# A change to a kernel

A Trainium2 kernel in raw Bass. Each change is traced through the code before it is run; then its result is given, and at the end why.

## The inputs

From the reference program:

~~~python
D_MODEL = 1024
BATCH = 1
SEQ = 512
DEPTH = 1
MEM_LEN = 256
POOL_WINDOWS = (2, 4, 8, 16)
POOL_GROUPS = 4
POOL_GROUP_DIM = D_MODEL // 8
POOL_DIM = POOL_GROUPS * POOL_GROUP_DIM
MLA_HEADS = 8
QK_NOPE_DIM = 128
QK_ROPE_DIM = 64
V_HEAD_DIM = 128
Q_LORA_RANK = 384
KV_LORA_RANK = 256
MLA_V_DIM = MLA_HEADS * V_HEAD_DIM
ROPE_THETA = 10000.0
Q_BLOCK = 128
XATTN_HEADS = 4
XATTN_HEAD_DIM = 128
XATTN_DIM = XATTN_HEADS * XATTN_HEAD_DIM
N_BRANCHES = 3
IN_SPLIT_SIZES = (POOL_DIM, Q_LORA_RANK, KV_LORA_RANK, QK_ROPE_DIM, XATTN_DIM, N_BRANCHES * D_MODEL)
D_IN = sum(IN_SPLIT_SIZES)
N_GROUPS = 4
EXPERTS_PER_GROUP = 8
N_EXPERTS = N_GROUPS * EXPERTS_PER_GROUP
TOP_K = 2
D_EXPERT = D_MODEL // 4
MOE_BLOCK = 128
RMS_EPS = 1e-6
NEG_INF = -1e30
DEPTH_2 = 2
HEAD_DIM = 64
A_Q_HEADS = 8
A_KV_HEADS = 2
WINDOW = 128
B_HEADS = 8
WIN_ROWS = 8
WIN_COLS = 16
QCOLS = 16
KCOLS = QCOLS + WIN_COLS
C_Q_HEADS = 8
C_KV_HEADS = 2
A_Q = A_Q_HEADS * HEAD_DIM
BRANCH_WIDTH = A_Q
def setup_inputs(seed=0):
    out = dict(first_inputs(seed))
    for name, value in second_inputs(seed + 1).items():
        if name != "x":
            out[name + "_2"] = value
    return out
def setup_inputs(seed=0):
    import zlib
    import numpy as np
    out = dict(_drawn_inputs(seed))
    spreads = {}
    factors = {'gate_b': 3.481,
     'q_norm_g': 3.494,
     'mem_norm_g': 3.924,
     'b_router_group': 5.914,
     'b_router_expert': 4.364,
     'ffn1_norm_2': 4.73,
     'mix_norm_2': 8.0,
     'sink_a_2': 8.0,
     'rpb_b_2': 6.037,
     'qnorm_c_2': 8.0,
     'knorm_c_2': 8.0,
     'ffn2_norm_2': 4.974,
     'final_norm_2': 2.728}
    for name, (base, spread) in spreads.items():
        noise = np.random.default_rng([zlib.crc32(name.encode()), seed]).standard_normal(out[name].shape)
        drawn = base * np.exp(spread * noise) if base else spread * noise
        out[name] = __import__('jax').numpy.asarray(drawn.astype(out[name].dtype))
    for name, factor in factors.items():
        out[name] = (out[name] * factor).astype(out[name].dtype)
    return out
~~~

## The kernel

This version passes the check below. Parts that the changes do not touch are left out, as marked.

~~~python
import math
from contextlib import ExitStack, contextmanager
import numpy as np
import concourse.bass as bass
from concourse import mybir
F32 = mybir.dt.float32
F32R = mybir.dt.float32r
I32 = mybir.dt.int32
ALU = mybir.AluOpType
ACT = mybir.ActivationFunctionType
AX = mybir.AxisListType
P = 128
D = 1024
DC = D // P
SEQ = 512
META = 16
L = SEQ + META
# ... lines 18 to 24 left out
WIN_COLS = 16
PANEL = 8
N_FF = 2816 // P
QUAD = 4
FAST_GROUPS = 2
PAIRS = DC // 2
FAST_UNITS = 2 * QUAD
LAST_UNITS = N_FF - FAST_GROUPS * FAST_UNITS
BLOCK = QUAD * P
# ... lines 34 to 42 left out
HID = 13
# ... lines 44 to 63 left out
G2 = {}
_at = 0
for _name, _n in (("mix", 8), ("ffn2", 8), ("next", 8), ("sink", 8), ("sink_meta", 2), ("qn", 1), ("kn", 1)):
    G2[_name] = _at
    _at += _n
N_G2 = _at
class Tally:
# ... lines 71 to 74 left out
    def now(self, name):
        value = self.n.get(name, 0)
        for register, per in self.open:
            if per.get(name, 0):
                value = register * per[name] + value
        return value
    def next(self, name, k=1):
        self.n[name] = self.n.get(name, 0) + k
        return self.now(name)
    def half(self, name, plus):
        value = (self.n.get(name, 0) + plus) // 2
        for register, per in self.open:
            value = register * (per[name] // 2) + value
        return value
# ... lines 89 to 93 left out
    def loop(self, eng, times, first=0, **per):
        per = {(("acc", int(k[3:])) if k.startswith("acc") else k): v for k, v in per.items()}
        assert per["panel"] % 2 == 0, "a loop's body takes panels from both slots alike"
        before = dict(self.n)
# ... lines 98 to 138 left out
    def __init__(self, M, scores, lo, hi, turns, values, scale, mode="plain", table=None, head=None,
                 opens=False, closes=False, to=None, sink=None):
        self.M, self.scores, self.lo, self.hi, self.turns, self.values = M, scores, lo, hi, turns, values
        self.scale, self.mode, self.table, self.head = scale, mode, table, head
# ... lines 143 to 145 left out
        self.bank, self.opens, self.acts, self.low, self.after = bank, opens, acts, low, after
PRODUCTS = [Product(0, True, 0, ("pool", 1), -3), Product(3, True, 1, ("pool", 2), 0), Product(2, True, 3, ("dve", 1), -1),
            Product(0, False, 2, ("dve", 2), 1), Product(1, True, 4, ("pool", 3), -2), Product(2, False, 5, ("pool", 4), 3),
            Product(3, False, 6, ("dve", 3), 2)]
A11, S1, S3, S2, A12, A22, S4 = range(7)
# ... lines 151 to 158 left out
        self.wide, self.slots, self.stride, self.tiles, self.scale = wide, slots, stride, tiles, scale
# ... lines 160 to 170 left out
def build(nc, mem, x, meta, positions, tables, g1, g2, tab, w8, w6, wp, wexp, y, rows_in, rows_out):
    ctx = ExitStack()
    def sb(name, shape, dt=F32):
        return ctx.enter_context(nc.sbuf_tensor(name, shape, dt))
    def sem(name):
        return ctx.enter_context(nc.semaphore(name))
    with ctx:
        X = sb("X", [P, DC, L])
        at = nc.sbuf_base
        h_hi = sb("h_hi", [P, DC, L], F32R)
        e_h_hi = nc.alloc_sbuf_tensor_at("e_h_hi", [P, 2 * W_COLS], F32, offset=at)
        at = nc.sbuf_base
        h_lo = sb("h_lo", [P, DC, L], F32R)
# ... lines 184 to 186 left out
        hid_hi = nc.alloc_sbuf_tensor_at("hid_hi", [P, HID, L], F32R, offset=at)
# ... lines 188 to 192 left out
        merged = sb("merged", [P, DC, L])
        raw = sb("raw", [P, 2, PANEL * P])
        at = nc.sbuf_base
        w_hi = sb("w_hi", [P, 2, PANEL * P], F32R)
        e_w_hi = nc.alloc_sbuf_tensor_at("e_w_hi", [P, W_COLS], F32, offset=at)
        at = nc.sbuf_base
        w_lo = sb("w_lo", [P, 2, PANEL * P], F32R)
# ... lines 200 to 202 left out
        kb = kv[:, 0:2 * L].rearrange("p (a c) -> p a c", a=2)
        vb = kv[:, 2 * L:].rearrange("p (a b c) -> p a b c", a=2, b=5)
        s_all = sb("s_all", [P, 4 * BANK])
        s_sb = s_all[:, 0:3 * 5 * P].rearrange("p (a c) -> p a c", c=5 * P)
        slots = s_all[:, 0:(AHEAD + 1) * BANK].rearrange("p (a c) -> p a c", c=BANK)
        at = nc.sbuf_base
        p_all = sb("p_all", [P, 2 * 2 * 3 * P])
        front_hi = nc.alloc_sbuf_tensor_at("front_hi", [P, 3 * BLOCK], F32R, offset=at)
        at_step = nc.alloc_sbuf_tensor_at("at_step", [P, 8, 2 * STEPS], F32R, offset=at + 4 * 1024)
        pT = p_all[:, 0:2 * 5 * P].rearrange("p (a b c) -> p a b c", a=2, b=5)
        t32 = sb("t32", [P, 3, L])
        cs = sb("cs", [P, 2, L])
        at = nc.sbuf_base
# ... lines 216 to 221 stand in the diff
        p2 = sb("p2", [P, N_G2])
        weigh = sb("weigh", [P, 2 * 2 + 2 * 2 + 3 * 2])
        sinks = sb("sinks", [P, 8 + 2 + 1])
        stat = sb("stat", [P, 2, AHEAD + 1])
        share = sb("share", [P, 2 * 4])
        q_root = sb("q_root", [P, 2 * 17])
        nought = sb("nought", [P, 1])
        ps = ctx.enter_context(nc.psum_tensor("ps", [P, 2 * N_ACC, BANK], F32))
# ... lines 230 to 252 left out
        layer_in = sem("layer_in")
# ... lines 254 to 259 left out
        acc_free = [sem(f"acc_free{i}") for i in range(N_ACC)]
        src_ready = sem("src_ready")
        squares = sem("squares")
        sums_ready = sem("sums_ready")
        normed_chunk = sem("normed_chunk")
        normed_hi = sem("normed_hi")
        h_ready = sem("h_ready")
# ... lines 267 to 296 left out
        s_four = sem("s_four")
        product_done = sem("product_done")
# ... lines 299 to 304 stand in the diff
        counts_ready = sem("counts_ready")
        rows_ready = sem("rows_ready")
# ... lines 307 to 340 left out
        def grouped_pairs(kind, meta=True):
# ... lines 342 to 344 left out
            for j in range(4):
                for i in range(4):
# ... lines 347 to 355 left out
                    pairs.append(Pair(
                        P, lambda h, j=j, i=i: qb[rows_of_head(h), j, META + P * i:META + P * (i + 1)],
                        keys, n + META, tiles,
                        lambda h, bank, i=i: ps[rows_of_head(h), bank, P * i:P * (i + 1)],
# ... lines 360 to 377 left out
        def blocked_pairs(meta=True):
            pairs = []
            for b in range(4):
                cols = slice(BLOCK_FROM[b], BLOCK_FROM[b] + KEY_COLS)
                table = lambda h, b=b: aux[:, h, TABLE_COLS * BLOCK_TYPE[b]:TABLE_COLS * (BLOCK_TYPE[b] + 1)]
                pairs.append(Pair(
# ... lines 384 to 386 left out
                    lambda h, bank, b=b: in_blocks(ps[rows_of_head(h), bank, :])[:, :, WIN_COLS * b:WIN_COLS * (b + 1)],
# ... lines 388 to 484 left out
        last_root = kb[:, 1, 0:SEQ]
        joint_sum = qb[:, 2, 0:SEQ]
        joint_gain, joint_weight = s_all[:, 448:448 + DC], sinks[:, 0:DC]
        def last_squares(c):
            return merged[:, c, :] if c else kb[:, 0, :]
        def squares_of(c):
            return s_sb[:, 2 * (c % 2), 0:L]
# ... lines 492 to 503 stand in the diff
            return flat(merged[:, 1:5, :])[:, 0:8 * m].rearrange("p (a c) -> p a c", c=m)
        block = ctx.enter_context(nc.Block())
        @block.tensor
        def _(pe):
# ... lines 508 to 520 left out
            def pair(hi, lo, j, n, at=0):
# ... lines 522 to 551 left out
            def h_all(n, at=0):
                return [h(k, n, at) for k in range(DC)]
# ... lines 554 to 566 left out
            def linear(n, acts, ready=None, b=None):
                if ready is None:
                    slot = T.n.get("panel", 0) % 2
                    panel_of = T.next("panel")
                    pe.wait_ge(hi_done, panel_of)
                    high_then_low(take(b), n, [w(slot, k) for k in range(len(acts))], acts, panel_of + 2)
                    return
                slot = panel()
                product(take(b), n, [w(slot, k) for k in range(len(acts))], acts, ready)
# ... lines 576 to 725 left out
            def normed():
# ... lines 727 to 951 left out
            def fast_pairs(n):
# ... lines 953 to 955 left out
                for p in range(PAIRS):
                    number = T.now("pair")
                    T.next("pair")
                    for i, one in enumerate(PRODUCTS):
                        if p == 0 and one.opens:
                            pe.wait_ge(acc_free[one.bank // 2], T.now(("acc", one.bank // 2)) + 1)
                        if p or one.after > 0:
                            pe.wait_ge(x_added, 7 * number + one.after)
# ... lines 964 to 989 left out
                        ins.then_inc(product_done, 1)
            def ffn(n=L):
                ready = normed()
                for g in range(FAST_GROUPS + 1):
                    def unit():
                        linear(n, h_all(n), None, 0)
                        linear(n, h_all(n), None, 1)
                    if g:
                        pe.wait_ge(x_added, 7 * T.now("pair") - 2)
                    linear(n, h_all(n), ready if g == 0 else None, 0)
                    if g == 0:
                        norm_sum(n, None, 2)
                    else:
# ... lines 1003 to 1012 stand in the diff
                with T.loop(pe, LAST_UNITS // 2 - 1, **LAST_IN):
                    unit()
                    unit()
                unit()
                def down(ready=None):
                    linear(n, [pair(hid_hi, hid_lo, k, n) for k in range(LAST_UNITS)], ready)
                with T.loop(pe, 3, first=2, **LAST_OUT):
                    down((hid_ready, base))
                    down()
                down()
                down()
# ... lines 1024 to 1097 left out
        def _(act):
            T = Tally()
            def split(m, count, width=PANEL):
                slot = m % 2
                act.wait_ge(raw_in[slot], 16 * count + 16)
                act.activation(w_hi[:, slot, 0:width * P], raw[:, slot, 0:width * P], ACT.Copy).then_inc(hi_done, 1)
            def full(b=None):
                b, k = T.acc(b)
                act.wait_ge(acc_full[b], k)
                return b, k
            def last_of_panel(b=None, then=PANEL):
                b, k = full(b)
                T.next("panel")
                split(T.n["panel"] + 1, T.half("panel", 1), then)
                return b, k
# ... lines 1113 to 1125 left out
            def attention(steps, kind, base=0):
                def exps(t):
# ... lines 1128 to 1133 left out
                    if s.mode == "plain":
                        act.activation(out, score_bank(t)[0:s.M, s.lo:s.hi], ACT.Exp, bias=top,
                                       scale=s.scale, accum_out=total).then_inc(acc_free[b], 1)
# ... lines 1137 to 1194 left out
            def merge(n, deep, branch=None):
                with T.loop(act, 2, **(MERGE8 if deep else MERGE4)) as i:
# ... lines 1197 to 1206 left out
                    for two in range(2):
                        if deep:
                            for one in range(2):
                                use = last_of_panel()
# ... lines 1211 to 1329 left out
            for t in range(4):
                first = picked[0][t]
                act.wait_ge(picked_in[t], 32)
                act.activation(first, first, ACT.Copy, scale=share[:, t:t + 1]).then_inc(weighed, 1)
            for one in range(2):
                split(PANELS_1 + one, PANELS_1 // 2)
            def high_part(d, n=L):
                act.wait_ge(normed_chunk, T.next("normed"))
                act.activation(h_hi[:, d, 0:n], t32[:, 2 * (d % 2), 0:n], ACT.Copy).then_inc(normed_hi, 1)
            def sum_root(n=L, b=None):
                b, k = full(b)
                act.activation(as_acc(t32[:, 1, 0:n], n), acc(b, n), ACT.Sqrt, scale=1.0 / D).then_inc(acc_free[b], 1)
            def pair_high(p, i):
                number = T.now("pair") + p
                if i in (A11, S1, S3, S2):
                    act.wait_ge(*{A11: (pair_in[p % 2], 16 * (number // 2 + 1)), S1: (s_one, number + 1),
                                  S3: (s_three, number + 1), S2: (s_two, number + 2)}[i])
                if i == S4:
                    act.wait_ge(s_four, number + 1)
                if i in s_banks:
                    src = s_banks[i]
                elif i == S1:
                    src = s_one_at
                else:
                    src = pair_raw(p, {A11: 0, A12: 1, A22: 3}[i])
                act.activation(hi_at(i), src, ACT.Copy).then_inc(pair_hi, 1)
            def fast_pairs():
                for p in range(PAIRS):
                    done = 7 * (T.now("pair") + p)
                    if p + 1 < PAIRS:
# ... lines 1360 to 1371 stand in the diff
                                   ACT.Copy).then_inc(v_hi, 1)
                for g in range(FAST_GROUPS + 1):
                    fast = g < FAST_GROUPS
                    units = FAST_UNITS if fast else LAST_UNITS
# ... lines 1376 to 1388 stand in the diff
                        act.activation(s_sb[:, j, 0:n], s_sb[:, j, 0:n], ACT.Silu).then_inc(silu_ready, 1)
                        if fast and closes:
                            full(1)
                            T.next("panel")
                        else:
                            last_of_panel(1, LAST_UNITS if closes else PANEL)
                        if fast:
                            m = n // 2
                            if u % 2 == 0:
                                fast_high(u // 2, m, 0, 2)
                            else:
# ... lines 1400 to 1417 stand in the diff
                    if kind != "b":
                        table_at = COLUMNS["cos_" + kind][0]
                        act.dma_start(flat(cs[:, :, :]), tables[:, table_at:table_at + 2 * L]).then_inc(table_in, 16)
                    if kind == "b":
                        with T.loop(act, 2, **(PAIRED_LOOP if meta else CLOSING_LOOP)) as g:
                            for c in range(2):
# ... lines 1424 to 1432 left out
                                act.activation(vb_flat[:, P * FIRST_TILE:P * (FIRST_TILE + 8)], acc_flat(b), ACT.Copy).then_inc(acc_free[b], 1)
                                paired_attention(blocked_pairs(meta), BLOCKED_B)
                    else:
                        def head_squares(c):
# ... lines 1437 to 1441 left out
                            act.activation(squares_of(c)[:, cols], v[:, cols], ACT.Square).then_inc(squares, 1)
                        def query_root(j):
# ... lines 1444 to 1447 left out
                            act.activation(q_root[:, 8 * j:8 * j + 8], ps[:, 2 * b, 0:8], ACT.Sqrt,
                                           bias=table("eps"), scale=1.0 / 64).then_inc(acc_free[b], 1)
# ... lines 1450 to 1472 left out
                            T.next("raw")
                        T.acc(ACC_O)
# ... lines 1475 to 1482 stand in the diff
                act.wait_ge(src_ready, T.next("src"))
                if b == 0:
                    act.dma_start(near, tables[0:64, COLUMNS["near"][0]:COLUMNS["near"][0] + COLUMNS["near"][1]])\
                       .then_inc(table_in, 16)
                for c in (2 * b, 2 * b + 1):
                    act.activation(last_squares(c), X[:, c, :], ACT.Square).then_inc(squares, 1)
                high_part(b)
            for c in range(N_ACC, DC):
                high_part(c)
            T.acc()
            b, k = full()
            root(b, last_root, SEQ, D)
            T.next("raw", 2 * MEM_LOOP["raw"] + 1 + MLA_PAIRS * MLA_LOOP["raw"])
# ... lines 1496 to 1505 stand in the diff
            T = Tally()
            def full(b=None):
                b, k = T.acc(b)
                ve.wait_ge(acc_full[b], k)
                return b, k
            def skip(b=None):
                return T.acc(b)
            def settle():
                ve.drain()
            def rows(ap, n):
                return as_acc(ap, n)
            def two_parts(hi, lo, value, signal):
                ve.tensor_scalar(hi, value, 1.0, None, ALU.mult)
                settle()
                ve.tensor_tensor(lo, value, hi.bitcast(F32), ALU.subtract).then_inc(signal, 1)
# ... lines 1521 to 1527 left out
            def p_of(gain, c):
                tile, at = gain
                return tile[:, at + c:at + c + 1]
# ... lines 1531 to 1537 left out
            def add_square(n, src):
                settle()
                tmp, total = t32[:, 1:2, 0:n], merged[:, 0:1, 0:n]
                ve.tensor_tensor(tmp, src, src, ALU.mult)
                settle()
                ve.tensor_tensor(total, total, tmp, ALU.add)
            def norm_of_summed(n, src, gain, write, layer=None):
                ve.drain().then_inc(sums_ready, 1)
# ... lines 1546 to 1603 left out
            def attention(steps, kind, base=0):
                def first(t):
# ... lines 1606 to 1620 left out
                def second(t):
# ... lines 1622 to 1634 left out
                def finish(s):
# ... lines 1636 to 1650 left out
            def paired_attention(pairs, shape, where, begun=None, later=None):
                scored, turned, exped, kept = T.now("p_scores"), T.now("p_turned"), T.now("p_exp"), T.now("p_spread")
                def first(t, h):
# ... lines 1654 to 1695 left out
                def finish(t):
# ... lines 1697 to 2089 left out
                ve.tensor_scalar(t32[:, 2 * (d % 2), 0:SEQ], x_seq(d), p_of((p1, G1["ffn"]), d), None, ALU.mult)\
# ... lines 2091 to 2135 left out
            for t in range(4):
                first, second = picked[0][t], picked[1][t]
                ve.wait_ge(weighed, t + 1)
                ve.scalar_tensor_tensor(first, second, share[:, 4 + t:5 + t], first, ALU.mult, ALU.add).then_inc(summed, 1)
            gained = {}
            def low_part(d, n=L):
# ... lines 2142 to 2156 stand in the diff
                number = T.now("pair") + p
                if i == S3:
                    ve.wait_ge(pair_in[p % 2], 16 * (number // 2 + 1))
                    ve.tensor_tensor(s_banks[S3], pair_raw(p, 0), pair_raw(p, 2), ALU.subtract).then_inc(s_three, 1)
                elif i == S2:
                    ve.wait_ge(s_one, number + 1)
                    ve.tensor_tensor(s_banks[S2], s_one_at, pair_raw(p, 0), ALU.subtract).then_inc(s_two, 1)
                else:
                    settle()
                    ve.tensor_tensor(s_banks[S4], pair_raw(p, 1), s_banks[S2], ALU.subtract).then_inc(s_four, 1)
# ... lines 2167 to 2222 stand in the diff
                      .then_inc(acc_free[b], 1)
                    settle()
                def fast_low(k, at, count):
                    ve.wait_ge(v_hi, T.next("v"))
# ... lines 2227 to 2235 stand in the diff
                        settle()
                        ve.tensor_tensor(v_all[:, 1, :], v_all[:, 7, :], v_all[:, 0, :], ALU.subtract).then_inc(v_ready, 1)
                        fast_low(k, 0, 2)
                        return
                    ve.tensor_tensor(v_all[:, 4:8:2, :], v, root, ALU.mult)
                    settle()
                    ve.tensor_tensor(v_all[:, 2:4, :], v_all[:, 6:7, :].to_broadcast([P, 2, m]), v_all[:, 1:8:6, :],
# ... lines 2243 to 2290 stand in the diff
                ve.tensor_scalar(sinks[:, 10:11], p2[:, G2["qn"]:G2["qn"] + 1], 64 ** -0.5, None, ALU.mult)
                settle()
                def blocks_first(ap):
                    return ap.rearrange("p (r b c) -> p b r c", b=4, c=WIN_COLS)
                for kind in "abc":
                    if kind == "b":
                        with T.loop(ve, 2, **(PAIRED_LOOP if meta else CLOSING_LOOP)) as g:
                            for c in range(2):
# ... lines 2299 to 2305 left out
                                ve.drain().then_inc(raw_q, 1)
# ... lines 2307 to 2322 left out
                                ve.drain().then_inc(q_ready, 1)
# ... lines 2324 to 2347 left out
                    if kind == "a":
                        use = full()
# ... lines 2350 to 2362 left out
                    else:
# ... lines 2364 to 2383 left out
                        ve.drain().then_inc(q_ready, 1)
# ... lines 2385 to 2392 left out
                    def values():
                        copy_values(ACC_O)
                        ve.drain().then_inc(q_ready, 1)
                    def last_queries():
# ... lines 2397 to 2406 left out
                        else:
                            ve.drain().then_inc(q_ready, 1)
                    paired_attention(grouped_pairs(kind, meta), GROUPED_A if kind == "a" else GROUPED_C, chunks, values,
                                     last_queries)
                    merge(n, False, False, kind == "c", at)
                settle()
# ... lines 2413 to 2419 stand in the diff
                ve.tensor_scalar(h[:, 0:META], X[:, c, 0:META], first_gain[:, c:c + 1], None, ALU.mult)
                ve.tensor_scalar(h[:, META:L], X[:, c, META:L], joint_gain[:, c:c + 1], None, ALU.mult).then_inc(normed_chunk, 1)
                gained[c] = T.next("normed")
            for b in range(N_ACC):
# ... lines 2424 to 2429 left out
                ve.drain().then_inc(src_ready, 1)
                if b < 2:
                    scaled_chunk(b)
            for c in range(DC):
# ... lines 2434 to 2437 left out
                if c == DC - 4:
                    b, k = full()
                    ve.tensor_scalar(joint_sum[0:rows_n, :], ps[0:rows_n, 2 * b, :], 1.0 / rows_n, None, ALU.mult)
                    ve.drain().then_inc(joint_ready, 1)
# ... lines 2442 to 2445 left out
                    ve.drain().then_inc(sums_ready, 1)
# ... lines 2447 to 2452 left out
            def scale_final(c):
                x_c = x_seq(c)
# ... lines 2455 to 2464 stand in the diff
                ve.scalar_tensor_tensor(merged[:, c, 0:SEQ], v, g, r, ALU.mult, ALU.mult).then_inc(y_ready, 1)
            norm_tail(SEQ, x_seq, (p1, G1["final2"]), DC, write_y)
        @block.gpsimd
        def _(pool):
# ... lines 2469 to 2472 left out
            def low_part(width):
                m = T.n.get("panel", 0)
                slot = m % 2
                pool.wait_ge(hi_done, T.next("panel"))
                cols = slice(0, width * P)
                pool.tensor_tensor(w_lo[:, slot, cols], raw[:, slot, cols], w_hi[:, slot, cols].bitcast(F32),
                                   ALU.subtract).then_inc(lo_done, 1)
            def several(n, width=PANEL):
# ... lines 2481 to 2494 stand in the diff
                    pool.tensor_tensor(lo_at(i), src, hi_at(i).bitcast(F32), ALU.subtract).then_inc(pair_lo_pool, 1)
            several(AHEAD_OF_MLA)
            with T.loop(pool, MLA_PAIRS, panel=4):
                for width in (ROPE_W, QUERY_W, LATENT_W, LATENT_W):
                    low_part(width)
# ... lines 2500 to 2548 left out
            pairs_of = dict(pair_in0=16 * PAIRS // 2, pair_in1=16 * PAIRS // 2, s_two=PAIRS, s_four=PAIRS, pair_lo=4 * PAIRS,
                            pair_hi=7 * PAIRS)
            with T.loop(pool, LAYERS, **LAYER_LOOP, **{name: 2 * FAST_GROUPS * k for name, k in pairs_of.items()}):
                for stage in range(3):
                    if stage == 1:
                        several(MIX_PANELS)
# ... lines 2555 to 2560 stand in the diff
                        several(DC, LAST_UNITS)
            low_part(PANEL)
            low_part(PANEL)
        @block.sync
        def _(sp):
            T = Tally()
            for half in range(2):
                chunks = slice(DC // 2 * half, DC // 2 * (half + 1))
                sp.dma_start(X[:, chunks, META:L], x[:, chunks, :]).then_inc(x_in[half], 16)
            sp.dma_start(mem_raw[:, 0:DC * MEM], mem).then_inc(mem_in, 16)
            sp.dma_start(X[:, :, 0:META], meta).then_inc(rest_in, 16)
# ... lines 2572 to 2586 left out
            def load_last():
                m = T.n.get("panel", 0)
                sp.wait_ge(lo_done, T.next("panel"))
                at = T.now("w6")
                T.next("w6")
                sp.dma_start(raw[:, m % 2, 0:LAST_UNITS * P], w6[bass.ds(at, 1), :, :].rearrange("a p n -> (a p) n"))\
# ... lines 2593 to 2599 stand in the diff
                    sp.wait_ge(pair_lo_pool, T.next("pair_lo", 4))
                at = T.now("wp")
                T.next("wp")
                to = flat((raw if p % 2 else qb)[:, :, :])[:, 0:4 * BLOCK]
# ... lines 2604 to 2707 left out
    after = np.where(p[None, :] <= p[:, None], 0, NEG)
    put("causal", np.concatenate([np.zeros((P, SEQ - P)), after], axis=1))
    before = np.where(p[None, :] >= p[:, None], 0, NEG)
# ... lines 2711 to 2726 left out
def weight_stream(a):
# ... lines 2728 to 2776 left out
    def ffn(w1, w2):
        for g in range(FAST_GROUPS + 1):
            at = FAST_UNITS * g
            for u in (ORDER if g < FAST_GROUPS else range(LAST_UNITS)):
                panel(cols(w1, P * (at + u), DC))
                panel(cols(w1, P * (N_FF + at + u), DC))
            if g < FAST_GROUPS:
                for p in range(PAIRS):
                    fast.append(panels_of([block_of(w2, at + k, P * (2 * p + d)) for d in range(2) for k in range(FAST_UNITS)],
                                          2 * FAST_UNITS))
            else:
                for d in range(DC):
                    deep.append(panels_of([block_of(w2, at + k, P * d) for k in range(LAST_UNITS)], LAST_UNITS))
# ... lines 2790 to 2826 left out
def laid_out(a):
# ... lines 2828 to 2831 left out
    g2 = []
    tab = []
    which = []
# ... lines 2835 to 2844 left out
        which.append(np.concatenate([at, last_row], axis=1))
    which = np.concatenate(which, axis=1)
# ... lines 2847 to 2880 left out
~~~

## The check

Each version is built for the chip and then run in the instruction-level simulator with its race detector on. The run must end, and the outputs must be finite and agree with the reference within bounds. A version can fail by a data race, a semaphore race, a deadlock, NaN or inf, wrong values, a read of memory that it has not written, or a refusal by the build. The simulator fills memory that was never written with NaN and refuses most reads of bytes that still belong to an earlier tile.

## Change 1, to the kernel above

~~~diff
--- before.py
+++ after.py
@@ -216,6 +216,8 @@
         aux = sb("aux", [P, 2, 864])
         front_lo = nc.alloc_sbuf_tensor_at("front_lo", [P, 3 * BLOCK], F32R, offset=at)
         at_column = nc.alloc_sbuf_tensor_at("at_column", [P, 8, P], F32R, offset=at)
+        fourth_hi = sb("fourth_hi", [P, BLOCK], F32R)
+        fourth_lo = sb("fourth_lo", [P, BLOCK], F32R)
         masks = sb("masks", [P, COLUMNS["band"][1]])
         const = sb("const", [P, RESIDENT])
         p1 = sb("p1", [P, N_G1])
@@ -299,6 +301,8 @@
         x_added = sem("x_added")
         v_ready = sem("v_ready")
         v_hi = sem("v_hi")
+        x_squared = sem("x_squared")
+        x_hi = sem("x_hi")
         root_inverse = sem("root_inverse")
         route_in = sem("route_in")
         moe_go = sem("moe_go")
@@ -492,12 +496,14 @@
         def pair_raw(p, i):
             tile = qb if p % 2 == 0 else raw
             return flat(tile[:, :, :])[:, BLOCK * i:BLOCK * (i + 1)]
-        def weights_at(front, tile, i):
-            return front[:, BLOCK * i:BLOCK * (i + 1)] if i < 3 else tile[:, (i - 3) // 2, BLOCK * ((i - 3) % 2):BLOCK * ((i - 3) % 2 + 1)]
+        def weights_at(front, fourth, tile, i):
+            if i <= S2:
+                return fourth[:, :] if i == S2 else front[:, BLOCK * i:BLOCK * (i + 1)]
+            return tile[:, 1, 0:BLOCK] if i == S4 else tile[:, 0, BLOCK * (i - A12):BLOCK * (i - A12 + 1)]
         def hi_at(i):
-            return weights_at(front_hi, w_hi, i)
+            return weights_at(front_hi, fourth_hi, w_hi, i)
         def lo_at(i):
-            return weights_at(front_lo, w_lo, i)
+            return weights_at(front_lo, fourth_lo, w_lo, i)
         s_one_at = merged[:, 5, 0:BLOCK]
         s_banks = {S2: ps[:, 5, :], S3: ps[:, 6, :], S4: ps[:, 7, :]}
         def v_halves(m):
@@ -1003,10 +1009,11 @@
                         pe.wait_ge(x_added, 7 * T.now("pair"))
                     linear(n, h_all(n), None, 1)
                     if g < FAST_GROUPS:
+                        linear(n, h_all(n), None, 0 if g else 3)
+                        linear(n, h_all(n), None, 1)
                         with T.loop(pe, FAST_UNITS // 2 - 1, **FAST_IN):
                             unit()
                             unit()
-                        unit()
                         fast_pairs(n)
                 base = T.now("hid")
                 T.next("hid", LAST_UNITS)
@@ -1360,12 +1367,29 @@
                         for i in range(7):
                             act.wait_ge(product_done, done + i + 1)
                             pair_high(p + 1, i)
-                act.wait_ge(product_done, done + A12 + 1)
+                act.wait_ge(product_done, done + A22 + 1)
                 split(T.n["panel"], T.half("panel", 0))
                 act.wait_ge(product_done, done + S4 + 1)
                 split(T.n["panel"] + 1, T.half("panel", 0))
                 T.next("pair", PAIRS)
-            def ffn(n=L, closing=False):
+            def finished_chunk(d, gain, n, b=None, then=PANEL, closing=False):
+                b, k = full(b)
+                T.next("panel")
+                def next_split():
+                    split(T.n["panel"] + 1, T.half("panel", 1), then)
+                if d < DC - 1:
+                    next_split()
+                act.wait_ge(acc_free[b], k + 1)
+                x = X[:, d, L - n:L]
+                if not closing:
+                    act.activation(h_hi[:, d, 0:n], x, ACT.Copy, scale=gain[0][:, gain[1] + d:gain[1] + d + 1]).then_inc(x_hi, 1)
+                act.activation(s_sb[:, 2 * (d % 2), 0:n], x, ACT.Square).then_inc(x_squared, 1)
+                if d == DC - 1:
+                    next_split()
+            def ffn(layer, n=L, closing=False, second=False):
+                def last_high(u, n):
+                    act.wait_ge(v_ready, T.next("v"))
+                    act.activation(hid_hi[:, u, 0:n], t32[:, u % 2, 0:n], ACT.Copy).then_inc(v_hi, 1)
                 def fast_high(k, m, at, count):
                     act.wait_ge(v_ready, T.next("v"))
                     act.activation(fast_hi[:, k, at * m:(at + count) * m], flat(v_halves(m)[:, at:at + count, :]),
@@ -1376,13 +1400,15 @@
                     for u in range(units):
                         closes = u == units - 1
                         j = u % 2
-                        b, k = full(0)
+                        b, k = full(3 if u == 1 and g == 0 else 0)
                         if u == 0 and g == 0:
                             sum_root(n, 2)
+                            if not second:
+                                act.dma_start(p2[:, :], g2[layer, :, :]).then_inc(layer_in, 16)
                         T.next("panel")
                         if fast and closes:
-                            pair_high(0, S2)
                             pair_high(0, A12)
+                            pair_high(0, A22)
                         else:
                             split(T.n["panel"] + 1, T.half("panel", 1), LAST_UNITS if closes else PANEL)
                         act.wait_ge(acc_free[b], k + 1)
@@ -1400,18 +1426,20 @@
                                 fast_high(u // 2, m, 2, 2)
                                 fast_high(u // 2, m, 4, 3)
                             if u == units - 2:
-                                for i in (A11, S1, S3):
+                                for i in (A11, S1, S3, S2):
                                     pair_high(0, i)
                             if closes:
-                                pair_high(0, A22)
                                 pair_high(0, S4)
                                 fast_pairs()
+                        else:
+                            last_high(u, n)
+                gain = (p2, G2["next"] if second else G2["mix"])
+                if not second:
+                    act.wait_ge(layer_in, 16 * (layer + 1))
                 for d in range(DC):
                     if d == DC - 2:
                         T.turn = 0
-                    last_of_panel(2 + d % 2 if d < DC - 2 else None, LAST_UNITS if d < DC - 2 else PANEL)
-                    if not closing:
-                        high_part(d)
+                    finished_chunk(d, gain, n, 2 + d % 2 if d < DC - 2 else None, LAST_UNITS if d < DC - 2 else PANEL, closing)
             def mixer(layer, n, at):
                 meta = n == L
                 for kind in "abc":
@@ -1475,8 +1503,7 @@
                         paired_attention(grouped_pairs(kind, meta), GROUPED_A if kind == "a" else GROUPED_C)
                     merge(n, False)
                 for d in range(DC):
-                    last_of_panel()
-                    high_part(d, n)
+                    finished_chunk(d, (p2, G2["ffn2"]), n)
             act.dma_start(masks[:, :], tables[:, COLUMNS["band"][0]:COLUMNS["band"][0] + COLUMNS["band"][1]])\
                .then_inc(table_in, 16)
             for b in range(N_ACC):
@@ -1496,10 +1523,9 @@
             for layer in range(LAYERS):
                 closing = layer == LAYERS - 1
                 n, at = (SEQ, META) if closing else (L, 0)
-                act.dma_start(p2[:, :], g2[layer, :, :]).then_inc(layer_in, 16)
-                ffn()
+                ffn(layer)
                 mixer(layer, n, at)
-                ffn(n, closing)
+                ffn(layer, n, closing, True)
             sum_root(SEQ)
         @block.vector
         def _(ve):
@@ -2142,15 +2168,14 @@
                 ve.wait_ge(normed_hi, gained[d])
                 ve.tensor_tensor(h_lo[:, d, 0:n], t32[:, 2 * (d % 2), 0:n], h_hi[:, d, 0:n].bitcast(F32),
                                  ALU.subtract).then_inc(h_ready, 1)
-            def next_chunk(d, gain, n=L):
-                settle()
-                ve.tensor_scalar(t32[:, 2 * (d % 2), 0:n], X[:, d, L - n:L], p_of(gain, d), None, ALU.mult).then_inc(normed_chunk, 1)
-                gained[d] = T.next("normed")
-                if d:
-                    low_part(d - 1, n)
-                if d == DC - 1:
-                    low_part(d, n)
-                add_square(n, X[:, d:d + 1, L - n:L])
+            def finished_chunk(d, gain, n, closing=False):
+                if not closing:
+                    ve.wait_ge(x_hi, T.next("x_hi"))
+                    ve.scalar_tensor_tensor(h_lo[:, d, 0:n], X[:, d, L - n:L], p_of(gain, d), h_hi[:, d, 0:n].bitcast(F32),
+                                            ALU.mult, ALU.subtract).then_inc(h_ready, 1)
+                ve.wait_ge(x_squared, T.next("x_squared"))
+                settle()
+                ve.tensor_tensor(merged[:, 0, 0:n], merged[:, 0, 0:n], s_sb[:, 2 * (d % 2), 0:n], ALU.add)
                 if d == DC - 1:
                     ve.drain().then_inc(sums_ready, 1)
             def pair_sum(p, i):
@@ -2167,56 +2192,55 @@
             def pair_low(p, i):
                 ve.wait_ge(pair_hi, 7 * (T.now("pair") + p) + i + 1)
                 ve.tensor_tensor(lo_at(i), s_banks[i], hi_at(i).bitcast(F32), ALU.subtract).then_inc(pair_lo_dve, 1)
+            def add_product(n, p, d, c, i):
+                m = n // 2
+                x = X[:, 2 * p + d, L - n + c * m:L - n + (c + 1) * m]
+                ve.wait_ge(product_done, 7 * (T.now("pair") + p) + i + 1)
+                return ve.scalar_tensor_tensor(x, ps[:, PRODUCTS[i].bank, 0:m], 0.5, x, ALU.mult, ALU.add)
             def fast_pairs(n):
                 m = n // 2
                 for p in range(PAIRS):
-                    done = 7 * (T.now("pair") + p)
                     more = p + 1 < PAIRS
-                    def half(d, c):
-                        return X[:, 2 * p + d, L - n + c * m:L - n + (c + 1) * m]
-                    def add(x, i):
-                        ve.wait_ge(product_done, done + i + 1)
-                        bank = ps[:, PRODUCTS[i].bank, 0:m]
-                        return ve.scalar_tensor_tensor(x, bank, 0.5, x, ALU.mult, ALU.add)
-                    add(half(0, 0), 0).then_inc(x_added, 1)
-                    pair_low(p, S4)
-                    if more:
+                    if p:
+                        add_product(n, p, 0, 0, A11).then_inc(x_added, 1)
+                        pair_low(p, S4)
+                        if more:
+                            pair_sum(p + 1, S3)
+                    add_product(n, p, 1, 1, S1).then_inc(x_added, 1)
+                    settle()
+                    add_product(n, p, 1, 1, S3).then_inc(x_added, 1)
+                    if p == 0:
+                        pair_low(p, S4)
                         pair_sum(p + 1, S3)
-                    add(half(1, 1), 1).then_inc(x_added, 1)
                     if more:
                         pair_sum(p + 1, S2)
-                    settle()
-                    add(half(1, 1), 2).then_inc(x_added, 1)
-                    if more:
                         pair_low(p + 1, S3)
                     settle()
-                    ve.wait_ge(product_done, done + 4)
                     bank = ps[:, PRODUCTS[S2].bank:PRODUCTS[S2].bank + 1, 0:m]
                     if n == L:
+                        ve.wait_ge(product_done, 7 * (T.now("pair") + p) + S2 + 1)
                         x = flat(X[:, 2 * p:2 * p + 2, :])[:, m:4 * m].rearrange("p (a c) -> p a c", c=m)
                         ve.scalar_tensor_tensor(x, bank.to_broadcast([P, 3, m]), 0.5, x, ALU.mult, ALU.add).then_inc(x_added, 1)
                     else:
-                        add(half(0, 1), S2)
+                        add_product(n, p, 0, 1, S2)
                         x = X[:, 2 * p + 1, L - n:L].rearrange("p (a c) -> p a c", c=m)
                         ve.scalar_tensor_tensor(x, bank.to_broadcast([P, 2, m]), 0.5, x, ALU.mult, ALU.add).then_inc(x_added, 1)
                     if more:
                         pair_low(p + 1, S2)
                         pair_sum(p + 1, S4)
                     settle()
-                    add(half(0, 0), A12).then_inc(x_added, 1)
-                    add(half(1, 0), A22).then_inc(x_added, 1)
-                    add(half(0, 1), S4).then_inc(x_added, 1)
+                    add_product(n, p, 0, 0, A12).then_inc(x_added, 1)
+                    add_product(n, p, 1, 0, A22).then_inc(x_added, 1)
+                    add_product(n, p, 0, 1, S4).then_inc(x_added, 1)
                 T.next("pair", PAIRS)
-            def ffn(gain, finish=False, n=L, closing=False):
+            def ffn(gain, finish=False, n=L, closing=False, layer=None):
                 m = n // 2
                 v_all = v_halves(m)
-                def gated(j, first=False, between=None):
-                    use = full(0)
+                def gated(j, first=False, b=0):
+                    use = full(b)
                     if first:
                         invert_root(n, 2)
                     scaled(s_sb[:, j, 0:n], use, n)
-                    if between is not None:
-                        between()
                     b, k = full(1)
                     ve.wait_ge(silu_ready, T.next("silu"))
                     ve.tensor_tensor(as_acc(t32[:, j, 0:n], n), acc(b, n), as_acc(s_sb[:, j, 0:n], n), ALU.mult)\
@@ -2227,9 +2251,9 @@
                     cols = slice(at * m, (at + count) * m)
                     ve.tensor_tensor(fast_lo[:, k, cols], flat(v_all[:, at:at + count, :]), fast_hi[:, k, cols].bitcast(F32),
                                      ALU.subtract).then_inc(hid_ready, 1)
-                def fast_unit(u, first=False, between=None):
+                def fast_unit(u, first=False, b=0):
                     j, k = u % 2, u // 2
-                    gated(j, first, between)
+                    gated(j, first, b)
                     v, root = (a[:, 0:n].rearrange("p (a c) -> p a c", c=m) for a in (t32[:, j, :], kb[:, 0, :]))
                     if u % 2 == 0:
                         ve.tensor_tensor(v_all[:, 0:8:7, :], v, root, ALU.mult)
@@ -2243,48 +2267,43 @@
                                      ALU.subtract).then_inc(v_ready, 1)
                     settle()
                     ve.tensor_tensor(v_all[:, 5, :], v_all[:, 4, :], v_all[:, 2, :], ALU.subtract).then_inc(v_ready, 1)
+                    if u == FAST_UNITS - 1:
+                        add_product(n, 0, 0, 0, A11).then_inc(x_added, 1)
                     fast_low(k, 2, 2)
                     fast_low(k, 4, 3)
                 def last_unit(u):
                     j = u % 2
                     gated(j)
                     v = t32[:, j, 0:n]
-                    ve.tensor_tensor(v, v, kb[:, 0, 0:n], ALU.mult)
-                    settle()
-                    ve.tensor_scalar(hid_hi[:, u, 0:n], v, 1.0, None, ALU.mult)
-                    settle()
+                    ve.tensor_tensor(v, v, kb[:, 0, 0:n], ALU.mult).then_inc(v_ready, 1)
+                    ve.wait_ge(v_hi, T.next("v"))
                     ve.tensor_tensor(hid_lo[:, u, 0:n], v, hid_hi[:, u, 0:n].bitcast(F32), ALU.subtract).then_inc(hid_ready, 1)
-                def first_sums():
-                    pair_low(0, S3)
-                    pair_low(0, S2)
-                    pair_sum(0, S4)
                 for g in range(FAST_GROUPS):
                     for u in range(FAST_UNITS):
                         if u == FAST_UNITS - 1:
-                            pair_sum(0, S3)
-                            pair_sum(0, S2)
-                        fast_unit(u, u == 0 and g == 0, first_sums if u == FAST_UNITS - 1 else None)
+                            for i in (S3, S2):
+                                pair_sum(0, i)
+                            for i in (S3, S2):
+                                pair_low(0, i)
+                            pair_sum(0, S4)
+                        fast_unit(u, u == 0 and g == 0, 3 if u == 1 and g == 0 else 0)
                         if finish and g == 0:
                             if u == 0:
                                 invert_final()
-                            elif u < FAST_UNITS - 1:
-                                scale_final(u - 1)
-                                if u > FAST_UNITS - 4:
-                                    scale_final(u + 1)
+                            elif u <= DC // 2:
+                                scale_final(2 * u - 2)
+                                scale_final(2 * u - 1)
                     fast_pairs(n)
                 for u in range(LAST_UNITS):
                     last_unit(u)
                 ve.memset(merged[:, 0, :], EPS * D / P)
+                if layer is not None:
+                    ve.wait_ge(layer_in, 16 * (layer + 1))
                 for d in range(DC):
                     if d == DC - 2:
                         T.turn = 0
                     add_to_x(n, d, 0.5, cols=slice(L - n, L), b=2 + d % 2 if d < DC - 2 else None)
-                    if closing:
-                        add_square(n, X[:, d:d + 1, L - n:L])
-                    else:
-                        next_chunk(d, gain, n)
-                if closing:
-                    ve.drain().then_inc(sums_ready, 1)
+                    finished_chunk(d, gain, n, closing)
             def mixer(n, at):
                 meta = n == L
                 ve.tensor_scalar(sinks[:, 0:10], p2[:, G2["sink"]:G2["sink"] + 10], -1.0, None, ALU.mult)
@@ -2413,7 +2432,7 @@
                 ve.memset(merged[:, 0, :], EPS * D / P)
                 for d in range(DC):
                     add_to_x(n, d, cols=slice(at, L))
-                    next_chunk(d, (p2, G2["ffn2"]), n)
+                    finished_chunk(d, (p2, G2["ffn2"]), n)
             upper, rows_n = slice(P // 2, P), P // 2
             def scaled_chunk(c):
                 h = t32[:, 2 * (c % 2), :]
@@ -2455,10 +2474,9 @@
                 ve.scalar_tensor_tensor(x_c, x_c, p_of((p1, G1["final"]), c), last_root, ALU.mult, ALU.mult)
             for layer in range(LAYERS):
                 T.turn = 0
-                ve.wait_ge(layer_in, T.next("layer") * 16)
                 closing = layer == LAYERS - 1
                 n, at = (SEQ, META) if closing else (L, 0)
-                ffn((p2, G2["mix"]), layer == 0)
+                ffn((p2, G2["mix"]), layer == 0, layer=layer)
                 mixer(n, at)
                 ffn((p2, G2["next"]), False, n, closing)
             def write_y(c, v, g, r):
@@ -2481,14 +2499,17 @@
                 with T.loop(pool, n // 2, panel=2):
                     low_part(width)
                     low_part(width)
-            def pair_lows(p):
+            def sum_one(p):
                 pool.wait_ge(pair_in[p % 2], T.next("pair_in%d" % (p % 2), 16))
                 pool.wait_ge(s_two, T.next("s_two"))
                 pool.wait_ge(pair_lo_pool, T.next("pair_lo", 4) + 2)
                 pool.tensor_tensor(s_one_at, pair_raw(p, 2), pair_raw(p, 3), ALU.add).then_inc(s_one, 1)
+            def pair_lows(p):
                 base = T.now("pair_hi")
                 T.next("pair_hi", 7)
                 for i, src in ((A11, pair_raw(p, 0)), (S1, s_one_at), (A12, pair_raw(p, 1)), (A22, pair_raw(p, 3))):
+                    if i == A12 and p + 1 < PAIRS:
+                        sum_one(p + 1)
                     pool.wait_ge(pair_hi, base + i + 1)
                     if i == A22:
                         pool.wait_ge(s_four, T.next("s_four"))
@@ -2555,6 +2576,7 @@
                     else:
                         with T.loop(pool, FAST_GROUPS, **GROUP_LOOP, **pairs_of):
                             several(2 * FAST_UNITS)
+                            sum_one(0)
                             for p in range(PAIRS):
                                 pair_lows(p)
                         several(2 * LAST_UNITS)
@@ -2593,7 +2615,7 @@
                   .then_inc(raw_in[m % 2], 16)
             def load_pair(p):
                 before = T.now("wp")
-                if p % 2:
+                if p == 1:
                     sp.wait_ge(s_one, before)
                     T.next("pair_lo", 4)
                 else:
~~~

### Trace

1. The hunks in order.
 - Two SBUF tensors, `fourth_hi` and `fourth_lo`, each [P, 512] F32R; semaphores `x_squared`, `x_hi`.
 - `weights_at`: S2 goes to `fourth`, A12/A22 to w slot 0, S4 to w slot 1.
 - PE: unit 1 is written out, on accumulator 3 when g is 0, and the trailing `unit()` goes.
 - ACT: the split waits for A22; `finished_chunk` replaces `last_of_panel` plus `high_part`; `last_high` is new; the `p2` DMA moves; S2 and A22 highs move one place earlier.
 - DVE: `finished_chunk` replaces `next_chunk`; `add_product`; A11 of pair 0 is added inside unit 7; `last_unit` uses ACT for the high part; `scale_final` goes two per unit; the `layer_in` wait moves.
 - Pool: `sum_one` is split out and pair p+1's sum is hoisted before A12's low of pair p.
 - SP: `p % 2` becomes `p == 1`.

2. Weight slots. A12=4 gives `tile[:, 0, 0:512]`, A22=5 gives `tile[:, 0, 512:1024]`, S4 gives `tile[:, 1, 0:512]`; none overlap. Unit 7 consumes panels 14 (slot 0) and 15 (slot 1). ACT's `full(0)` shows slot 0 consumed before `pair_high(0, A12)` and `pair_high(0, A22)`; `full(1)` precedes `pair_high(0, S4)`. After the last pair, slot 0 is last read by A22, and `act.wait_ge(product_done, done + A22 + 1)` covers it; slot 1 waits for S4. The high sequence stays A11, S1, S3, S2, A12, A22, S4, matching `base + i + 1`. The growth is 4096 bytes per partition; sizes of some tensors are in left-out lines, so no total can be formed.

3. PE counts. For g<2: unit 0, unit 1, then 3 trips of two units: 8 = FAST_UNITS. The loop starts after 4 panels, so slot parity holds. With g=0, unit 1 uses accumulator 3 on PE (`0 if g else 3`), ACT (`3 if u == 1 and g == 0`) and DVE (`b`). Could its banks 6, 7 meet `s_banks`? Those are written by DVE at u=7, long after DVE itself read accumulator 3 in unit 1. Closed.

4. Pool hoist, the risk of a hang. `sum_one(q)` waits `T.next("pair_lo", 4) + 2` = 4q+6. For q=1 it is issued after only A11 and S1 of pair 0, so 2 completed lows. Does 10 arrive? That needs a starting credit of 8. The passing SP code bears this out: loading pair 2 waits 12, and the qb buffer needs exactly pair 0's 4 lows, so credit 8 is the two-buffer start. A smaller credit, 4, would ask for pair 1's lows before loading pair 2, which also works, yet the pool at q=1 would then stand at 4+2=6 below 10. But the passing code needs 6 for q=0 with no low completed, so 4 is excluded. The initialising line is left out; the counts fit 8, giving 4q-2 completed lows, exactly A11 and S1 of pair q-1.

5. Other waits of `sum_one(p+1)`: `s_two` at p+2 counts, with the starting credit seen in ACT's `number + 2`, means S2 of pair p exists; DVE makes it in pair p-1 or at u=7. It does not need A12. Overwriting `s_one_at` is ordered against DVE's S2 read by `s_two`, against ACT's S1 read by the pool's wait for `base + S1 + 1`, and against the pool's own S1 low by the 4q+6 wait. The Trainium skill's GPSIMD page warns that consecutive Pool instructions are no barrier between cores; that semaphore wait supplies the order.

6. SP. The old p=3 load into `raw` relied on `s_one` of pair 2 coming after pair 1's lows. The hoist breaks that, since `sum_one(2)` now precedes A12/A22 of pair 1. The new branch waits `pair_lo` 16, credit 8 plus 8 lows: pairs 0 and 1 finished. A22's low also waits `s_four`, so DVE's S4 read is covered. p=1 still waits `s_one` ≥ 1, and `sum_one(0)` follows `several(2 * FAST_UNITS)`. `sum_one(3)` sits in `pair_lows(2)`, after pair 1's lows, so no cycle with that load. Per group four `sum_one` calls match `s_two=PAIRS`.

7. DVE at u=7. `pair_low(0, S3)` and `(0, S2)` wait for highs 3 and 4, which ACT gives at the end of unit 6. S1's high needs `sum_one(0)`, whose 16 panel lows need splits through panel 15; ACT splits 14 and 15 in unit 6 before the highs. No cycle.

8. `add_product(n, 0, 0, 0, A11)` waits for product A11 before `fast_low(3, 2, 2)`. Does A11 need those lows? A11 has `acts` 0, and positions 0 and 1 are published by the even unit's `fast_low(k, 0, 2)`. Bank 0 opens on accumulator 0's release in `gated`, earlier. The weight low is pool 1, available. The `hid_ready` thresholds in PE lines 964–989 are left out; the three-part publication (0–1, 2–3, 4–6) matches the product order 0, 1, 3, 2, 4, but the printed lines cannot prove the threshold. This remains a risk.

9. `fast_pairs` on DVE, p=0: `x_added` order is A11, S1, S3, S2, A12, A22, S4, as before, so the `after` values hold: S2 (bank 0) needs 1, S4 (bank 3) needs 2, A22 (bank 2) needs 3. S1 and S3 both add to half (1,1); `settle()` stands between. `pair_low(0, S4)` waits for ACT's S4 high, which needs only `s_four` from u=7. `pair_sum(1, S2)` waits `s_one` 2, which step 5 shows reachable. Bank 5 is rewritten only after DVE waited for ACT's S2 high; banks 6 and 7 likewise. At p=1..2 the order of DVE lows remains S3, S2, S4 per pair. The last pair skips all `more` work.

10. `finished_chunk`. ACT reads `X` after `acc_free[b]` ≥ k+1, released by DVE's `add_to_x`; that function's body is left out, and the same k+1 form is used for Silu's input. DVE forms `h_lo` after `x_hi`, so the X written by `add_to_x` is visible without a drain. Square slot d+2 reuses slot d: ACT waits for chunk d+2's add, and chunk d+1's `settle()` drained the reader. `merged` sums are separated by `settle()`. Closing skips `x_hi` on both sides. ACT's last split comes later at d=7, and neither wait before it depends on that panel.

11. `last_unit`. One `v_ready` and one `v_hi` per unit; both sides call `T.next("v")`. `t32[:, u % 2]` is rewritten two units later, after DVE waited `v_hi`. `hid_hi` is published through the dependent `hid_ready`. The preceding settle in `gated` orders the multiply.

12. `p2`. The DMA follows `sum_root(n, 2)`, which needs `sums_ready`, drained after DVE's last `p2` read and after `x_hi` from ACT's. Readers wait 16*(layer+1) on ACT and DVE. One DMA is outstanding at a time, so no mixed increments.

13. `scale_final`: u=1..4 scale 0–1, 2–3, 4–5, 6–7; all eight precede A11's add at u=7.

14. Weighing: no fault appears. The riskiest new access is A11's add ahead of the last two `fast_low` calls, supported by `Product(0, True, 0, ("pool", 1), -3)` and the even-unit publication; next is the hoisted sum, supported by the 4q+6 count. The unseen thresholds and space leave some doubt. The forecast is a pass.

Verdict before the run: it passes the check (chance of passing: 80 in 100).

### Result

The version passed the check. It also gave the right result on a Trainium2 chip.

## Why change 1 passed

A near version failed with a data race:

~~~text
RaceCondition: Single-core race (core 0)
WRITE(p2) without proper synchronization with prior op READ(p2) which is Activation instruction #1023, but this WRITE is only synchronized with Activation instructions through #1022. The current op is SDMA packets on HWDGE queue of Activation (qActDynamicHW) engines 0,1,2,3,4,5,6,7,8,9,10,11,12,13,14,15 (#18 on engine 0).
Prior Instruction I-21678 : ACT Activation wait:S[acc_free1]>=133 out=[dt.float32r@h_hi_set+3696:[[4224, 128], [1, 528]]] in=[dt.float32@X_set+3696:[[4224, 128], [1, 528]], 0, dt.float32@p2_set+23:[[36, 128], [1, 1]], 0] func=ActivationFunctionType.Copy  update:S[x_hi]++1
[cut]
~~~

From that version to this one (the hunks that bear on the fault; 2 others are left out):

~~~diff
--- before.py
+++ after.py
@@ -1404,4 +1404,6 @@
                         if u == 0 and g == 0:
                             sum_root(n, 2)
+                            if not second:
+                                act.dma_start(p2[:, :], g2[layer, :, :]).then_inc(layer_in, 16)
                         T.next("panel")
                         if fast and closes:
@@ -1433,4 +1435,6 @@
                             last_high(u, n)
                 gain = (p2, G2["next"] if second else G2["mix"])
+                if not second:
+                    act.wait_ge(layer_in, 16 * (layer + 1))
                 for d in range(DC):
                     if d == DC - 2:
@@ -1520,8 +1524,7 @@
                 closing = layer == LAYERS - 1
                 n, at = (SEQ, META) if closing else (L, 0)
-                act.dma_start(p2[:, :], g2[layer, :, :]).then_inc(layer_in, 16)
-                ffn()
+                ffn(layer)
                 mixer(layer, n, at)
-                ffn(n, closing, True)
+                ffn(layer, n, closing, True)
             sum_root(SEQ)
         @block.vector
@@ -2295,4 +2298,6 @@
                     last_unit(u)
                 ve.memset(merged[:, 0, :], EPS * D / P)
+                if layer is not None:
+                    ve.wait_ge(layer_in, 16 * (layer + 1))
                 for d in range(DC):
                     if d == DC - 2:
@@ -2470,8 +2475,7 @@
             for layer in range(LAYERS):
                 T.turn = 0
-                ve.wait_ge(layer_in, T.next("layer") * 16)
                 closing = layer == LAYERS - 1
                 n, at = (SEQ, META) if closing else (L, 0)
-                ffn((p2, G2["mix"]), layer == 0)
+                ffn((p2, G2["mix"]), layer == 0, layer=layer)
                 mixer(n, at)
                 ffn((p2, G2["next"]), False, n, closing)
~~~

The easiest place to break was the reload of `p2`. The change makes ACT read it: `scale=gain[0][:, gain[1] + d:gain[1] + d + 1]`, signalled by `x_hi`.

The near version issued the `p2` DMA at the top of the layer loop. Its message names that pair: a write of `p2` against an ACT Copy reading `p2_set+23`, which is G2 "next" at 16 plus chunk 7, with `X_set+3696` = 7 × 528. The write was ordered only through Activation #1022; the read is #1023. The deciding rule, from the message, is that a DMA on ACT's queue is not ordered after ACT's earlier compute by program order. The Trainium skill's PSUM page agrees that a sequencer waits only for dispatch.

Here the DMA follows `sum_root(n, 2)`. DVE waits `x_hi` for chunk 7, then runs `ve.drain().then_inc(sums_ready, 1)`; the sum and `full(2)` bring that back to ACT. PE's own wait is in left-out lines; the pass agrees with it. New data is guarded by `layer_in` waits on both readers.

Before the change DVE read the gain and raised `normed_chunk`, and `high_part` made ACT wait for it, so the DMA at the loop's top was safe.

The trace in hindsight. The forecast was right. Step 12 decided it: the DMA comes after `sum_root(n, 2)`, behind a drain that follows `x_hi`. Step 14 nevertheless ranked the early A11 add and the hoisted sum as riskier than `p2`. Recounted: 4q+6 gives 10 for pair 1, and credit 8 plus 2 lows meets it; the load of pair 3 waits 16. Steps 4, 8, 10 and 12 rested on left-out lines: the starting credit, the `hid_ready` thresholds, the body of `add_to_x`, and PE's wait on `sums_ready`. The pass settles for this build that space suffices and that these orders hold in the simulator; the chip also gave the right result.

To carry over. When a change moves a read of a reloaded buffer onto the engine that issues the reload DMA, check that a semaphore raised by that read, or by a later compute instruction of that engine, reaches the engine before the DMA, or that an explicit drain of the engine stands between; program order on that engine's queue does not order the two.
